# A change to a kernel

A Trainium2 kernel in Tile. Each change is traced through the code before it is run; then its result is given, and at the end why.

## The inputs

From the reference program:

~~~python
D_MODEL = 1024
BATCH = 1
SEQ = 256
DEPTH = 1
LRU_WIDTH = 512
LRU_BLOCKS = 8
LRU_BD = LRU_WIDTH // LRU_BLOCKS
LRU_C = 8.0
CONV_W = 4
DIFF_HEADS = 4
DIFF_HD = 64
DIFF_QBLK = 128
SWA_HEADS = 8
SWA_KV_HEADS = 2
SWA_GROUP = SWA_HEADS // SWA_KV_HEADS
SWA_HD = 64
WINDOW = 128
SWA_BLK = WINDOW
N_BRANCHES = 3
BRANCH_WIDTH = 512
REL_BUCKETS = 32
REL_MAX_DIST = 128
N_ATTN_HEADS = DIFF_HEADS + SWA_HEADS
N_EXPERTS = 32
TOP_K = 4
D_FF = 1024
SWIGLU_LIMIT = 7.0
SWIGLU_ALPHA = 1.702
MOE_BLK = 128
NORM_EPS = 1e-6
NEG_INF = -1e30
IN_SPLITS = (LRU_WIDTH, LRU_WIDTH,
             DIFF_HEADS * 2 * DIFF_HD, DIFF_HEADS * 2 * DIFF_HD, DIFF_HEADS * 2 * DIFF_HD,
             SWA_HEADS * SWA_HD, SWA_KV_HEADS * SWA_HD, SWA_KV_HEADS * SWA_HD,
             N_BRANCHES * D_MODEL)
IN_WIDTH = sum(IN_SPLITS)
MEM_LEN = 256
SSM_WIDTH = 512
SSM_GROUP = 16
SSM_GROUPS = SSM_WIDTH // SSM_GROUP
SSM_STATE = 64
DSA_HEADS = 8
DSA_HEAD_DIM = 64
IDX_HEADS = 4
IDX_DIM = 64
def setup_inputs(seed=0):
    out = dict(first_inputs(seed))
    for name, value in second_inputs(seed + 1).items():
        if name != "x":
            out[name + "_2"] = value
    return out
def setup_inputs(seed=0):
    import zlib
    import numpy as np
    out = dict(_drawn_inputs(seed))
    spreads = {}
    factors = {'norm_mix': 3.009,
     'lru_ba': 8.0,
     'lru_bx': 8.0,
     'diff_qnorm': 3.5,
     'diff_knorm': 8.0,
     'diff_subln': 3.221,
     'swa_qnorm': 6.079,
     'swa_knorm': 4.982,
     'swa_sinks': 5.72,
     'b1': 4.225,
     'b2': 5.015,
     'g_mem_2': 8.0,
     'lam_re_2': 200.0,
     'c_re_2': 175.616,
     'g_q_2': 30.292,
     'g_k_2': 28.281,
     'g_qm_2': 8.0,
     'g_km_2': 8.0,
     'b_expert_2': 34.092,
     'lam_im_2': 64.0,
     'log_dt_2': 64.0,
     'b_re_2': 64.0,
     'b_im_2': 64.0,
     'c_im_2': 64.0,
     'w_glu_2': 4.536,
     'g_ffn_2': 6.79,
     'b_group_2': 8.0}
    for name, (base, spread) in spreads.items():
        noise = np.random.default_rng([zlib.crc32(name.encode()), seed]).standard_normal(out[name].shape)
        drawn = base * np.exp(spread * noise) if base else spread * noise
        out[name] = jnp.asarray(drawn.astype(out[name].dtype))
    for name, factor in factors.items():
        out[name] = (out[name] * factor).astype(out[name].dtype)
    return out
~~~

## The kernel

This version passes the check below. Parts that the changes do not touch are left out, as marked.

~~~python
import math
from contextlib import ExitStack
import numpy as np
import concourse.bass as bass
import concourse.tile as tile
from concourse import mybir
from concourse._compat import with_exitstack
F32 = mybir.dt.float32
F32R = mybir.dt.float32r
BF = mybir.dt.bfloat16
I32 = mybir.dt.int32
AF = mybir.ActivationFunctionType
OP = mybir.AluOpType
# ... lines 14 to 57 left out
def lay_out(g):
    consts, hot = shape_constants()
    first = {"c": as_columns(g["c"]), "norm_mix": as_columns(g["norm_mix"]), "b_ada": as_columns(g["b_ada"]),
# ... lines 61 to 107 left out
def two_block_kernel(ctx: ExitStack, tc: tile.TileContext, A, spans, out, stop=None, dbg=None, only=None):
    nc = tc.nc
    PE, V, S, G = nc.tensor, nc.vector, nc.scalar, nc.gpsimd
# ... lines 111 to 117 left out
    ring = ctx.enter_context(tc.tile_pool(name="ring", bufs=NRING))
    const = ctx.enter_context(tc.tile_pool(name="const", bufs=1))
    res = ctx.enter_context(tc.tile_pool(name="res", bufs=1))
# ... lines 121 to 161 left out
    def CW(name):
        pack, o, m = spans[name]
        return packs[pack][:, o:o + m]
# ... lines 165 to 184 left out
        V.tensor_scalar(n, n, RMAGIC, None, op0=OP.subtract)
# ... lines 186 to 197 left out
        V.scalar_tensor_tensor(y, q, 1.0, s, op0=OP.add, op1=OP.mult)
    def split(hi, lo, x, eng=None, scale=1.0, src=None):
        act(hi, x, AF.Copy, scale=scale)
# ... lines 201 to 276 left out
    mc = res.tile([128, 48], F32)
# ... lines 278 to 289 left out
    def transpose_feats(psp, x, evac, part=range(4)):
        for k2 in part:
            p = psp.tile([128, 2, 2, 128], F32, tag="tp", name="tp")
# ... lines 293 to 297 left out
    def rows(ps, dst, cols):
        for hf in range(2):
            p = ps.tile([128, 512], F32, tag="tp", name="prow")
            for k in range(4):
                PE.matmul(p[:, 128 * k:128 * k + 128], cols[:, 4 * hf + k:4 * hf + k + 1].to_broadcast([128, 128]), ident, start=True, stop=True)
            act(dst[:, 512 * hf:512 * hf + 512], p, AF.Copy)
    def pj_tiles(ps, bufs):
        return lambda n: ps.tile([128, 512], F32, tag="pj", name="pg", bufs=bufs)[:, 0:n]
    def mixer1(cx):
        ps = cx.enter_context(tc.tile_pool(name="psA", bufs=2, space=PSUM))
# ... lines 308 to 314 left out
        pa = main.enter_context(tc.tile_pool(name="pa1", bufs=1, side="right"))
# ... lines 316 to 330 left out
            else:
                specs.append(lambda n=at[0]: row_blocks(lambda v: up_rows(v, n)))
        out_blocks = []
        specs += [lambda dc=dc: out_blocks[dc] for dc in range(2)]
        W = Weights(tail, 6, specs)
        with tc.tile_pool(name="t0", bufs=1, side="right") as t0:
            hot = t0.tile([33, 766], F32)
            nc.sync.dma_start(hot, A["hot"])
            rb = t0.tile([33, 12], F32)
            V.memset(rb, NEG)
            nc.sync.dma_start(rb[0:32, :], A["rel_bias"])
            nc.sync.dma_start(xres, A["x"].rearrange("o (t p) d -> p (o t) d", p=128))
            condp = pa.tile([128, 8, 32], F32)
            V.memset(condp, 0.0)
            th = t0.tile([128, 8], F32)
            act(th, CW("c"), AF.Tanh, scale=0.5)
            V.tensor_scalar(th, th, 0.5, 0.5, op0=OP.mult, op1=OP.add)
            V.tensor_tensor(condp[:, :, 0], CW("c"), th, OP.mult)
            dtab = dram.tile([12, 383], F32)
            for w, (h0, hn) in enumerate(((0, 4), (4, 8))):
                pb = ps.tile([8, 383], F32, tag="tp", name="pb")
                PE.matmul(pb[0:hn, :], rb[:, h0:h0 + hn], hot[:, 383 * w:383 * w + 383], start=True, stop=True)
                bt = t0.tile([8, 383], F32, tag=f"bt{w}", name="bt")
                V.tensor_copy(bt[0:hn, :], pb[0:hn, :])
                S.dma_start(dtab[h0:h0 + hn, :], bt[0:hn, :])
            xhat = t0.tile([128, 2, 1024], F32)
            rms_hat(t0, xres, xhat, "n1")
            xT = t0.tile([128, 8, 256], F32)
            pg = ps.tile([128, 512], F32, tag="pj", name="pg", bufs=2)
            for q in range(4):
                w = load_cols(A["w_ada"][0], 512 * q, 512)
                for k in range(8):
                    for j in range(4):
                        PE.matmul(pg[32 * j:32 * j + 32, 128 * q:128 * q + 128], condp[:, k, :],
                                  w[:, k, 128 * j:128 * j + 128], start=(k == 0), stop=(k == 7))
                if q == 1:
                    transpose_feats(ps, xhat, lambda k, i_: V.tensor_copy(xT[:, k, :], i_))
            ms_ = t0.tile([128, 512], F32)
            act(ms_, pg, AF.Copy)
            pc = ps.tile([128, 16], F32, tag="tp", name="pc")
            for q in range(4):
                PE.matmul(pc[:, 4 * q:4 * q + 4], ms_[:, 128 * q:128 * q + 128], CW("sel4"), start=True, stop=True)
            V.tensor_tensor(mc[:, 0:16], pc, CW("b_ada")[:, 0:16], OP.add)
            s1 = t0.tile([128, 8], F32)
            V.scalar_tensor_tensor(s1, mc[:, 8:16], 1.0, CW("norm_mix"), op0=OP.add, op1=OP.mult)
            for k in range(8):
                hk = t0.tile([128, 256], F32, tag="hk", name="hk", bufs=4)
                V.tensor_scalar(hk, xT[:, k, :], s1[:, k:k + 1], mc[:, k:k + 1], op0=OP.mult, op1=OP.add)
                act(hT[0][:, k, :], xT[:, k, :], AF.Identity, scale=s1[:, k:k + 1], bias=mc[:, k:k + 1])
                if k < 6:
                    W.more(V if k % 2 else G)
                V.tensor_tensor(hT[1][:, k, :], hk, hT[0][:, k, :].bitcast(F32), OP.subtract)
        pa = main.enter_context(tc.tile_pool(name="pa2", bufs=1, side="right"))
        sm = main.enter_context(tc.tile_pool(name="smA", bufs=2, side="right"))
        dqT, dkT = (merged[:, i, :].rearrange("p (a b) -> p a b", a=4) for i in range(2))
        dv = pa.tile([128, 2, 512], F32)
        sqT = pa.tile([128, 4, 256], F32)
        skT = pa.tile([128, 256], F32)
        sv = pa.tile([128, 2, 128], F32)
        lru = pa.tile([128, 4 * 1024 + 12], F32)
        grg, xc, ti = (lru[:, 1024 * i:1024 * i + 1024].rearrange("p (a b) -> p a b", a=4) for i in range(3))
        xpad = lru[:, 3072:].rearrange("p (a b) -> p a b", a=4)
        V.memset(xpad[:, :, 0:3], 0.0)
        o = {}
        def pair(name, tag):
            o[name] = [keep.tile([128, 4, 256], F32R, tag=f"o{tag}{i}", name=f"o{tag}{i}") for i in range(2)]
        pair("diff", 0)
        pair("swa", 1)
        lanes = Lanes(6)
        def bias_stream():
            hank = lru[:, 0:3072].rearrange("p (h n) -> p h n", h=12)
            base = dtab[:, :]
            S.dma_start(hank, bass.AP(tensor=base.tensor, offset=base.offset, ap=[[1, 128], [383, 12], [1, 256]]))
            for c in range(6):
                yield 2
                p = ps.tile([128, 512], F32, tag="o", name="po")
                PE.matmul(p, CW("anti"), hank[:, 2 * c:2 * c + 2, :].rearrange("p a b -> p (a b)"), start=True, stop=True)
                act(bias_t[:, 2 * c:2 * c + 2, :].rearrange("p a b -> p (a b)"), p, AF.Copy)
        def ada_stream(i):
            for c in range(16 + 2 * i, 48, 4):
# ... lines 411 to 428 stand in the diff
        load_pack(pa, "second", S)
        gq = pa.tile([128, 4], F32)
        V.tensor_scalar(gq[:, 0:1], CW("diff_qnorm"), 0.125, None, op0=OP.mult)
        V.tensor_scalar(gq[:, 1:2], CW("swa_qnorm"), 0.125, None, op0=OP.mult)
        V.tensor_scalar(gq[:, 2:3], CW("diff_subln"), 0.8, None, op0=OP.mult)
        nlam = pa.tile([128, 1], F32)
        ls = pa.tile([128, 2], F32)
        le = pa.tile([128, 2], F32)
        sp = pa.tile([128, 4], F32)
        t1 = pa.tile([128, 4], F32)
        z = pa.tile([128, 4], F32)
        z2 = pa.tile([128, 4], F32)
        hb = pa.tile([128, 8], F32)
        def small_stream():
            lv = CW("diff_lambda").rearrange("p (a b) -> p a b", a=4)
            lp = sm.tile([128, 256], F32, tag="adar0", name="lp", bufs=1)[:, 0:128].rearrange("p (a b) -> p a b", a=2)
            V.tensor_tensor(lp, lv[:, 0:4:2, :], lv[:, 1:4:2, :], OP.mult)
            V.tensor_reduce(ls, lp, AX.X, OP.add)
            exp_small(pa, le, ls, "le")
            V.scalar_tensor_tensor(nlam, le[:, 1:2], -(0.8 - 0.6), le[:, 0:1], op0=OP.add, op1=OP.subtract)
            yield 4
            lam = CW("lru_lambda")
            V.tensor_scalar(t1, lam, -1.0, None, op0=OP.mult)
            V.tensor_tensor(z, lam, t1, OP.min)
            exp_small(pa, z, z, "sp")
            V.tensor_scalar(z2, z, 2.0, None, op0=OP.add)
            yield 3
            V.reciprocal(z2, z2)
            V.tensor_tensor(z, z, z2, OP.mult)
            V.tensor_tensor(z2, z, z, OP.mult)
            V.tensor_scalar(sp, z2, 1.0 / 15, 1.0 / 13, op0=OP.mult, op1=OP.add)
            for k in (11, 9, 7, 5, 3, 1):
                V.tensor_tensor(sp, sp, z2, OP.mult)
                V.tensor_scalar(sp, sp, 1.0 / k, None, op0=OP.add)
            V.tensor_tensor(sp, sp, z, OP.mult)
            yield 1
            V.tensor_scalar(t1, t1, 0.0, None, op0=OP.max)
            V.scalar_tensor_tensor(sp, sp, 2.0, t1, op0=OP.mult, op1=OP.add)
            V.tensor_scalar(sp, sp, 2.0, None, op0=OP.mult)
            V.tensor_scalar(hb[:, 0:4], CW("lru_ba"), 0.5, None, op0=OP.mult)
            V.tensor_scalar(hb[:, 4:8], CW("lru_bx"), 0.5, None, op0=OP.mult)
            yield
        lanes.add(5, "small", small_stream())
        def head_norm(p, nh, dh, q):
            n = nh * dh
            sq = sm.tile([128, 512], F32, tag="hsq", name="hsq", bufs=1)
            act(sq[:, :n], p, AF.Square)
            ms = sm.tile([128, nh], F32, tag="hms", name="hms")
            V.tensor_reduce(ms, sq[:, :n].rearrange("p (h d) -> p h d", d=dh), AX.X, OP.add)
            rs = sm.tile([128, nh], F32, tag="hrs", name="hrs")
            rsqrt(sm, rs, ms, 1.0 / dh, "hr")
            V.tensor_tensor(q, p.rearrange("p (h d) -> p h d", d=dh), rs.unsqueeze(2).to_broadcast([128, nh, dh]), OP.mult)
        def finish_heads(q, nt, dst, gain, t):
            yield 2
            p = ps.tile([128, 4, 128], F32, tag="tp", name="tpq")
            for i in range(nt):
                PE.transpose(p[:, i, :], q[:, 128 * i:128 * i + 128], ident)
            act(dst[:, :, 128 * t:128 * t + 128], p[:, :nt, :], AF.Copy, scale=gain)
        ready = {}
        def on_tm(name, t, p):
            if name in ("dq", "dk", "sq"):
                q = sm.tile([128, 512], F32, tag="hq", name="hq")
                if name == "sq":
                    for k in range(2):
                        act(q.rearrange("p (g k d) -> p k g d", g=4, k=2)[:, k], p[:, 256 * k:256 * k + 256].rearrange("p (g d) -> p g d", d=64), AF.Copy)
                else:
                    act(q, p, AF.Copy)
                head_norm(q, 8, 64, q.rearrange("p (h d) -> p h d", d=64))
                dst, gain = {"dq": (dqT, gq[:, 0:1]), "dk": (dkT, CW("diff_knorm")), "sq": (sqT, gq[:, 1:2])}[name]
                lanes.quick(name, finish_heads(q, 4, dst, gain, t))
            elif name == "dv":
                act(dv[:, t, :], p, AF.Copy)
            elif name == "skv":
                act(sv[:, t, :], p[:, 128:256], AF.Copy)
                q = sm.tile([128, 512], F32, tag="hq", name="hq")
                act(q[:, 0:128], p[:, 0:128], AF.Copy)
                head_norm(q[:, 0:128], 2, 64, q[:, 0:128].rearrange("p (h d) -> p h d", d=64))
                lanes.quick(name, finish_heads(q, 1, skT.unsqueeze(1), CW("swa_knorm"), t))
            elif name == "xr":
                q = sm.tile([128, 512], F32, tag="hq", name="hq")
                act(q, p, AF.Copy)
                lanes.quick(name, finish_heads(q, 4, xpad[:, :, 3:259], 1.0, t))
            elif name == "gr":
                q = sm.tile([128, 512], F32, tag="hq", name="hq")
                raw = sm.tile([128, 512], F32, tag="hsq", name="hsq", bufs=1)
                act(raw, p, AF.Copy)
# ... lines 515 to 520 left out
        def diff_stream(hp, b):
# ... lines 522 to 544 left out
            pt = ps.tile([128, 2, 2, 128], F32, tag="tp", name="tpa")
# ... lines 546 to 549 left out
            act(aT[:, :, :b + 1, :], pt[:, :, :b + 1, :], AF.Copy)
# ... lines 551 to 556 left out
            on = sm.tile([128, 256], F32, tag="on", name="on")
            act(on, po.rearrange("p a d -> p (a d)"), AF.Copy)
            head_norm(on, 2, 128, on.rearrange("p (h d) -> p h d", d=128))
            yield 2
            pt = ps.tile([128, 2, 128], F32, tag="tp", name="tpo")
# ... lines 562 to 564 left out
        def swa_stream(gp, b):
# ... lines 566 to 596 left out
            for a in range(2):
                pt = ps.tile([128, 2, 2, 128], F32, tag="tp", name="tpa")
# ... lines 599 to 602 left out
                act(aT[:, :, :b + 1, :], pt[:, :, :b + 1, :], AF.Copy)
# ... lines 604 to 659 left out
        def main1():
            first = True
            for what, *at in PLAN1:
                if what == "gate":
                    yield from gate(*at)
                elif what == "up":
                    n, = at
                    yield from lanes.until(("lru", "diff", "swa")[n])
                    if n == 0:
# ... lines 669 to 672 left out
                        rows(ps, gm_bc, mc[:, 16:24])
# ... lines 674 to 699 left out
        V.scalar_tensor_tensor(gn, mc[:, 32:40], 1.0, CW("norm_ffn"), op0=OP.add, op1=OP.mult)
# ... lines 701 to 744 left out
    class Route:
# ... lines 746 to 761 left out
        def turn(self, dc):
            for k2 in range(2 * dc, 2 * dc + 2):
                p = self.ps.tile([128, 2, 2, 128], F32, tag="tp", name="tp")
# ... lines 765 to 767 left out
                act(self.xT[:, 2 * k2:2 * k2 + 2, :].rearrange("p k n -> p (k n)"), p.rearrange("p k t n -> p (k t n)"), AF.Copy)
# ... lines 769 to 777 left out
        def logits(self, lg, const):
# ... lines 779 to 784 left out
            act(ls, self.pl[0:m, :], AF.Copy)
# ... lines 786 to 790 left out
        def split3(self, tag):
            self.parts = [self.pm.tile([128, 2, 1024], BF, name=f"{tag}{i}") for i in range(3)]
            for i, b in enumerate(self.parts):
                for t in range(2):
                    act(b[:, t, :], self.u[:, t, :], AF.Copy)
# ... lines 796 to 801 left out
        def places(self, sel, tag, meanwhile):
            selb = self.pr.tile([128, 2, 32], BF, name=tag + "selb")
            V.tensor_copy(selb, sel)
            p = self.ps.tile([128, 2, 32], F32, tag="tp", name=tag + "pp")
# ... lines 806 to 808 left out
            pn = self.ps.tile([1, 32], F32, tag="tp", name=tag + "pn")
# ... lines 810 to 822 left out
    def expert_phase(cx, name, hb, tri, wt, pos, cnt, m0, mx, rest, loads, n_up, w2_rows, up_part, bias, glu, up_shape, t_bufs, between=None, beside=None, finale=None):
# ... lines 824 to 836 left out
        def gather(oh, xg, m, tag):
# ... lines 838 to 843 left out
            act(xg, pg, AF.Copy)
        def weights_T(woh, wT, m=128, tag="t"):
# ... lines 846 to 848 left out
            act(wT[0:m], pt[0:m], AF.Copy)
        def turn(g, n2, m, x, tag):
# ... lines 851 to 856 left out
            act(aT[:, 0:h], pt[:, 0:128 * h].rearrange("p (c n) -> p c n", n=128), AF.Copy)
# ... lines 858 to 867 left out
        def collect(ys, p0, py, m):
            dw = 8 * m
            for d in range(128 // m):
# ... lines 871 to 873 left out
                else:
                    act(o_, i_, AF.Copy)
# ... lines 876 to 1025 left out
    def split_b1():
        b1f, b1p = E1["b1f"], E1["b1p"]
        def copy(p0, p1, c):
            act(b1p[p0:p1, c], b1f[p0:p1, c], AF.Copy)
# ... lines 1030 to 1039 left out
    def start_route1(ps):
# ... lines 1041 to 1046 left out
        for hf in range(2):
            p = ps.tile([128, 512], F32, tag="o", name="pshift")
            for k in range(4):
                PE.matmul(p[:, 128 * k:128 * k + 128], mc[:, 24 + 4 * hf + k:25 + 4 * hf + k].to_broadcast([128, 128]), ident, start=True, stop=True)
            route.shift.append(p)
        p = ps.tile([128, 32], F32, tag="tp", name="pcr")
        for k in range(8):
            PE.matmul(p, mc[:, 24 + k:25 + k].to_broadcast([128, 128]), w[:, k, :], start=(k == 0), stop=(k == 7))
# ... lines 1055 to 1057 left out
    def finish_route1(ps, route):
# ... lines 1059 to 1082 left out
        pT = ps.tile([32, 2, 128], F32, tag="tp", name="pwt")
# ... lines 1084 to 1086 left out
        act(wtT, pT, AF.Copy)
        V.tensor_scalar(wt1, wt1, 0.5, None, op0=OP.mult)
# ... lines 1089 to 1093 left out
    def experts1(cx):
# ... lines 1095 to 1149 left out
        def finale(bank, mt):
# ... lines 1151 to 1153 left out
            for j in range(2):
                p = bank("u")
                for k in range(4):
                    PE.matmul(p[:, 128 * k:128 * k + 128], mc[:, 40 + 4 * j + k:41 + 4 * j + k].to_broadcast([128, 128]),
                              ident, start=True, stop=True)
                act(gf[:, 512 * j:512 * j + 512], p, AF.Copy)
# ... lines 1160 to 1174 left out
        V.tensor_scalar(n, n, RMAGIC, None, op0=OP.subtract)
# ... lines 1176 to 1178 left out
    def sin_cos(sn, cs, r, half=3.1415925, scale=1.0):
# ... lines 1180 to 1183 left out
        act(cs, cs, AF.Copy, scale=-2.0, bias=1.0)
# ... lines 1185 to 1188 left out
        def tile(self, shape, dt=F32, tag=None, name=None):
            n = int(np.prod(shape[1:]))
            v = self.ap[:, self.o:self.o + n]
            self.o += n
            if dt != F32:
                v = v.bitcast(dt)
            if len(shape) == 3:
                v = v.rearrange("p (a b) -> p a b", a=shape[1])
            return v
    def prepare2(bank):
# ... lines 1199 to 1244 left out
        for c in range(4):
# ... lines 1246 to 1250 left out
            if c >= 2:
                act(vm[:, :, 256 * (c - 2):256 * (c - 2) + 256], p, AF.Copy)
            else:
# ... lines 1254 to 1264 left out
                for t in range(2):
                    act(kmT[:, 2 * c:2 * c + 2, 128 * t:128 * t + 128], pt[:, 256 * t:256 * t + 256].rearrange("p (h n) -> p h n", h=2),
                        AF.Copy, scale=CW("g_km_2"))
# ... lines 1268 to 1316 left out
        V.scalar_tensor_tensor(decay, q_, 1.0, s2, op0=OP.add, op1=OP.mult)
# ... lines 1318 to 1374 left out
    def mixer2(cx):
# ... lines 1376 to 1380 left out
        ps = cx.enter_context(tc.tile_pool(name="psC", bufs=2, space=PSUM))
        main = new_stack()
        pa = main.enter_context(tc.tile_pool(name="pc1", bufs=1, side="right"))
# ... lines 1384 to 1432 left out
        pa = main.enter_context(tc.tile_pool(name="pc2", bufs=1, side="right"))
# ... lines 1434 to 1453 left out
        def finish(q, nt, dst, gain, t):
            yield 2
            p = ps.tile([128, 4, 128], F32, tag="tp", name="tpq")
            for i in range(nt):
                PE.transpose(p[:, i, :], q[:, 128 * i:128 * i + 128], ident)
            act(dst[:, :, 128 * t:128 * t + 128], p[:, :nt, :], AF.Copy, scale=gain)
        def hv(ap):
            return ap.rearrange("p (h d) -> p h d", d=64)
        def on_tm(name, t, p):
            q = sm.tile([128, 512], F32, tag="hq", name="hq")
            if name == "idx":
                scale = rs[:, t:t + 1]
                act(q[:, 0:320], p[:, 128:448], AF.Copy, scale=scale)
                act(q[:, 384:448], p[:, 0:64], AF.Copy, scale=scale)
                act(vd[:, t, :], p[:, 64:128], AF.Copy, scale=scale)
                act(wis[:, t, :], p[:, 448:452], AF.Copy, scale=rs_idx[:, t:t + 1])
# ... lines 1470 to 1477 left out
            act(q, p, AF.Copy, scale=rs[:, t:t + 1])
# ... lines 1479 to 1524 left out
        def turn(s_):
            out_ = []
            for a in range(2):
                pt = ps.tile([128, 2, 2, 128], F32, tag="tp", name="tpa")
# ... lines 1529 to 1532 left out
                act(aT, pt, AF.Copy)
# ... lines 1534 to 1582 left out
            py = ps.tile([128, 256], F32, tag="py", name="py", bufs=1)
# ... lines 1584 to 1768 left out
        V.scalar_tensor_tensor(sw, sw, 0.5, gate, op0=OP.mult, op1=OP.mult)
# ... lines 1770 to 1844 left out
~~~

## The check

Each version is built for the chip and then run in the instruction-level simulator with its race detector on. The run must end, and the outputs must be finite and agree with the reference within bounds. A version can fail by a data race, a semaphore race, a deadlock, NaN or inf, wrong values, a read of memory that it has not written, or a refusal by the build. The simulator fills memory that was never written with NaN and refuses most reads of bytes that still belong to an earlier tile. Tile gives a tile its slot at its first write; tiles of one tag take their slots in the order in which the code first writes them, while other ready work may be reordered; a deadlock over slots is found when the kernel is built.

## Change 1, to the kernel above

~~~diff
--- before.py
+++ after.py
@@ -411,18 +411,18 @@
                 w = pa.tile([128, 8, 256], F32, tag=f"adaw{i}", name="adaw")
                 S.dma_start(w, A["w_ada"][0][:, 128 * c:128 * c + 256].rearrange("(k p) f -> p k f", p=128))
                 yield 2
+                p = ps.tile([128, 256], F32, tag="tp", name="pada")
+                for k in range(8):
+                    j = k % 4
+                    PE.matmul(p[32 * j:32 * j + 32, :], condp[:, k, :], w[:, k, :], start=(k < 4), stop=(k >= 4))
                 r = sm.tile([128, 256], F32, tag=f"adar{i}", name="adar", bufs=1)
-                V.tensor_scalar(r, w[:, 0, :], condp[:, 0, 0:1], None, op0=OP.mult)
-                for k in range(1, 8):
-                    V.scalar_tensor_tensor(r, w[:, k, :], condp[:, k, 0:1], r, op0=OP.mult, op1=OP.add)
-                    if k == 3:
-                        yield
-                yield 2
+                act(r, p, AF.Copy)
+                yield 1
                 p = ps.tile([128, 2], F32, tag="tp", name="pg2")
                 for j in range(2):
                     PE.matmul(p[:, j:j + 1], r[:, 128 * j:128 * j + 128], one_col, start=True, stop=True)
+                V.tensor_tensor(mc[:, c:c + 2], p, CW("b_ada")[:, c:c + 2], OP.add)
                 yield
-                V.tensor_tensor(mc[:, c:c + 2], p, CW("b_ada")[:, c:c + 2], OP.add)
         for i in range(2):
             lanes.add(3 + i, "ada", ada_stream(i))
         lanes.add(2, "bias", bias_stream())
~~~

### Trace

1. The diff has one hunk, inside `ada_stream(i)`.
 - It adds a PSUM tile `p` [128, 256] F32 in tag "tp", and eight matmuls of `condp[:, k, :]` with `w[:, k, :]` into partition groups 32j.
 - It removes the V chain (`tensor_scalar` plus seven `scalar_tensor_tensor`) that filled `r`, with its inner `yield`. `r` now comes from `act(r, p, AF.Copy)`.
 - `yield 2` becomes `yield 1`, and the add into `mc` moves ahead of the last `yield`.

2. Arithmetic. The old code formed r[q, f] = sum over k of w[q,k,f]·condp[q,k,0], and `one_col` summed q. In the new code `lhsT = condp[:, k, :]` is [128, 32] and `rhs = w[:, k, :]` is [128, 256], so the output is [32, 256]. Row 0 of each group holds the sum over q. Rows 1..31 come from columns 1..31 of `condp`, which `V.memset(condp, 0.0)` zeroed; only column 0 is written later, by `V.tensor_tensor(condp[:, :, 0], ...)`. They are finite zeros.

3. Loop by hand. k=0: j=0, rows 0:32, start. k=3: j=3, rows 96:128, start. k=4: j=0, rows 0:32, no start, stop, adds to k=0. k=7: j=3, rows 96:128, adds to k=3. Row 32j holds the k=j and k=j+4 contributions. All eight k are counted once.

4. Does a start for j=1 clear the bits of j=0? The Trainium skill's PSUM page makes the zero region one bank times the 32-partition quadrants written. k=1 writes quadrant 1 only, so k=4 still finds quadrant 0's bits set and adds. Four groups stand open together in four quadrants, which that page calls independent. Every group has K=128, so only column tiles differ, not row tiles, and the row-tile collision cannot arise.

5. Is all of `p` written before `act` reads it? Four groups of 32 partitions by 256 columns cover [128, 256]. No unwritten byte is read.

6. Second reduction. `pg2` takes `r[:, 128*j:128*j+128]` [128,128] against `one_col`. The removed form needed `one_col` to weigh every partition equally by one for `mc` to be right. The same vector now adds rows 0, 32, 64 and 96 plus zeros. The result lands at mc columns c and c+1, as before, differing only by fp32 rounding order.

7. Is `condp` still live? It is taken from pool "pa1" on `main`, outside `t0`. Rebinding `pa` to "pa2" does not close pa1, and the removed lines already read `condp[:, k, 0:1]` here. The new read covers 32 columns of the same tile, all written by the memset.

8. Legality. Both operands are F32 in SBUF and the output is F32 in PSUM at partition 0, 32, 64 or 96. A row is 1024 bytes, inside one 2 KiB bank. `act` is ScalarE reading PSUM and writing SBUF, both allowed. Tag "tp" already carries [128, 512] F32, so PSUM does not grow; SBUF does not grow either.

9. Slots of "tp", bufs=2. Can two live tiles block each other? The new `p` is written eight times and read by `act` with no yield between. Its inputs are `w`, from a DMA before `yield 2`, and `condp`; neither needs a later "tp" tile. `pg2` was formerly held over a yield and is now filled and read at once. The pressure across yields falls.

10. Slot "adar0", bufs=1, is shared with `lp`. If `lp` is first written between `r` and its matmuls, it waits for `pg2`. `pg2` needs `r` and a "tp" slot. `lp` leads only to `ls`, `le` and `nlam`, and its own tile is read by the reduce with no yield. The first trip of `small_stream` writes `lp` before its first yield, while `ada_stream` first yields 2. The `Lanes` turn rule is left out, so the exact interleaving is unread, but the span in which `r` is held is shorter than before.

11. Trips: i=0 takes c=16, 20, ..., 44; i=1 takes 18, ..., 46. Columns 16..47 of `mc` are each written once, disjointly. The add now comes earlier, so `rows(ps, gm_bc, mc[:, 16:24])` and later readers cannot see it later than before. Semaphores come from Tile's tracking of `p`, `r` and `mc`; none is written by hand.

12. Forecast: the riskiest new access is the non-start matmul for k>=4 beside other open groups in one bank. `j = k % 4` with `p[32 * j:32 * j + 32, :]` closes it, one group per quadrant. What remains is the unseen lane order for slots. The version is expected to pass.

Verdict before the run: it passes the check (chance of passing: 92 in 100).

### Result

The version passed the check. It also gave the right result on a Trainium2 chip.

## Why change 1 passed

A near version deadlocked:

~~~text
DeadlockException: Deadlock detected!
Tile w_1543 (needed by I-1544, InstDMACopy from kernel.py::132) is waiting for a slot of tag 'w' (without tag= or offset=, a tile's tag is its name) of pool 'ring' (bufs=2); all of that tag's slots are held by w_1175, w_1343.
Tile tpq_1214 (needed by I-1215, InstMatmult from kernel.py::485) is waiting for a slot of tag 'tp' of pool 'psA' (bufs=2); all of that tag's slots are held by pg2_1194, pg2_1197.
If the tiles on a line above must be live at the same time, raise bufs= for their tag or give some of them another tag.
  line 1841, in kernel: with tile.TileContext(nc) as tc:
~~~

From that version to this one:

~~~diff
--- before.py
+++ after.py
@@ -422,6 +422,6 @@
                 for j in range(2):
                     PE.matmul(p[:, j:j + 1], r[:, 128 * j:128 * j + 128], one_col, start=True, stop=True)
+                V.tensor_tensor(mc[:, c:c + 2], p, CW("b_ada")[:, c:c + 2], OP.add)
                 yield
-                V.tensor_tensor(mc[:, c:c + 2], p, CW("b_ada")[:, c:c + 2], OP.add)
         for i in range(2):
             lanes.add(3 + i, "ada", ada_stream(i))
~~~

The change could most easily have broken over the two slots of tag "tp" in pool psA. Two `ada_stream` lanes run, and each fills a `pg2` tile there. In this version `V.tensor_tensor(mc[:, c:c + 2], p, CW("b_ada")[:, c:c + 2], OP.add)` stands before the last `yield`, so a `pg2` tile has its last reader before another lane can ask for a "tp" slot.

The near version differs only in having that add after the `yield`. Its message names pg2_1194 and pg2_1197 as holders of both slots, while tpq_1214, the first write in `finish_heads`, waits. The adds that would free them stand later in the code. Which instruction kept them from going first is not named. The ring line, with w_1175 and w_1343 held, is likely a consequence of the same stall.

The kernel before the change also added after the `yield`, but with the Vector chain's inner `yield` and a `yield 2` before `pg2`. That spacing likely kept the lanes from blocking there; the `Lanes` rule is not printed.

The deciding rule, from the message, is that a tile cannot take a slot while all of its tag's slots are held. The four matmul groups are sound by the Trainium skill's PSUM page: a start clears bits only in the quadrants it writes.

The trace in hindsight. The forecast was right. Step 9 decided it: `pg2` "was formerly held over a yield and is now filled and read at once", which is exactly the line the near version differs by. Steps 2 to 4 recount correctly: eight k, two per quadrant, 256 columns in one bank. Step 11's columns 16 to 47 also recount.

Step 12 ranked the matmuls with k >= 4 as the riskiest access, though the near version shows that the slots held over the yield were the sharper risk. Step 10 and the doubt in step 12 rested on the left-out `Lanes` rule; the build settles the slot order, and the chip run supports the quadrant accumulation.

To carry over. When an edit changes the yields of interleaved streams that share a PSUM tag, count the tiles each stream holds across a yield against `bufs`, and where they can hold all the slots, check that nothing keeps their last readers from going before the next write that needs a slot.
